# A change to a kernel

A Trainium2 kernel in Tile. Each change is traced through the code before it is run; then its result is given, and at the end why.

## The inputs

From the reference program:

~~~python
D_MODEL = 1024
BATCH = 1
SEQ = 1024
DEPTH = 1
N_MIXERS = 2
FNET_GROUPS = 8
FNET_GROUP_DIM = D_MODEL // FNET_GROUPS
DIFF_HEADS = 8
DK = D_MODEL // (2 * DIFF_HEADS)
DV = 2 * DK
QK_WIDTH = DIFF_HEADS * 2 * DK
V_WIDTH = DIFF_HEADS * DV
Q_BLOCK = 128
ALIBI_MAX_BIAS = 8.0
D_FF = 2816
CONV_WIDTH = 3
LN_EPS = 1e-5
ALPHA = (2.0 * DEPTH) ** 0.25
BETA = (8.0 * DEPTH) ** -0.25
kernel_name = "hybrid_fnet_diffattn_encoder"
_drawn_inputs = setup_inputs
def setup_inputs(seed: int = 0) -> dict:
    key = jax.random.key(seed)
    keys = iter(jax.random.split(key, 64))
    def nrm(shape, scale):
        return jax.random.normal(next(keys), shape, jnp.float32) * scale
    def gain(n):
        return 1.0 + nrm((n,), 0.02)
    d = {}
    d["x"] = nrm((BATCH, SEQ, D_MODEL), 1.0)
    d["c"] = nrm((BATCH, D_MODEL), 1.0)
    def ada(prefix):
        d[prefix + "ada_w"] = nrm((D_MODEL, 6 * D_MODEL), 0.5 * D_MODEL ** -0.5)
        d[prefix + "ada_b"] = nrm((6 * D_MODEL,), 0.01)
    def ln(name):
        d[name + "_g"] = gain(D_MODEL)
        d[name + "_b"] = nrm((D_MODEL,), 0.01)
    def ffn(prefix):
        d[prefix + "ffn_w_up"] = nrm((D_MODEL, 2 * D_FF), BETA * D_MODEL ** -0.5)
        d[prefix + "ffn_conv_w"] = nrm((CONV_WIDTH, 2 * D_FF), CONV_WIDTH ** -0.5)
        d[prefix + "ffn_conv_b"] = nrm((2 * D_FF,), 0.01)
        d[prefix + "ffn_w_down"] = nrm((D_FF, D_MODEL), BETA * D_FF ** -0.5)
    ada("l0_")
    d["l0_fnet_w_out"] = nrm((D_MODEL, D_MODEL), BETA * D_MODEL ** -0.5)
    ln("l0_ln_mix")
    ffn("l0_")
    ln("l0_ln_ffn")
    ada("l1_")
    w_qk = nrm((D_MODEL, 2 * QK_WIDTH), D_MODEL ** -0.5)
    w_v = nrm((D_MODEL, V_WIDTH), BETA * D_MODEL ** -0.5)
    d["l1_attn_w_in"] = jnp.concatenate([w_qk, w_v], axis=1)
    d["l1_attn_lambda_q1"] = nrm((DK,), 0.1)
    d["l1_attn_lambda_k1"] = nrm((DK,), 0.1)
    d["l1_attn_lambda_q2"] = nrm((DK,), 0.1)
    d["l1_attn_lambda_k2"] = nrm((DK,), 0.1)
    d["l1_attn_subln_g"] = gain(DV)
    d["l1_attn_w_out"] = nrm((V_WIDTH, D_MODEL), BETA * V_WIDTH ** -0.5)
    ln("l1_ln_mix")
    ffn("l1_")
    ln("l1_ln_ffn")
    return d
def setup_inputs(seed=0):
    import zlib
    import numpy as np
    out = dict(_drawn_inputs(seed))
    spreads = {}
    factors = {'l0_ada_b': 8.0,
     'l0_ln_mix_g': 7.338,
     'l0_ln_mix_b': 14.852,
     'l0_ffn_conv_b': 64.0,
     'l0_ln_ffn_g': 8.004,
     'l0_ln_ffn_b': 16.336,
     'l0_ffn_w_up': 3.813,
     'l0_ffn_conv_w': 3.782,
     'l0_ffn_w_down': 3.751}
    for name, (base, spread) in spreads.items():
        noise = np.random.default_rng([zlib.crc32(name.encode()), seed]).standard_normal(out[name].shape)
        drawn = base * np.exp(spread * noise) if base else spread * noise
        out[name] = __import__('jax').numpy.asarray(drawn.astype(out[name].dtype))
    for name, factor in factors.items():
        out[name] = (out[name] * factor).astype(out[name].dtype)
    return out
~~~

## The kernel

This version passes the check below.

~~~python
import math
from contextlib import ExitStack
import concourse.bass as bass
import concourse.tile as tile
from concourse import mybir
from concourse._compat import with_exitstack
F32 = mybir.dt.float32
F32R = mybir.dt.float32r
AF = mybir.ActivationFunctionType
ALU = mybir.AluOpType
MS = bass.MemoryType
S = 1024
D = 1024
F = 2816
NB = F // 128
KT = D // 128
ALPHA = 2.0 ** 0.25
EPS = 1e-5
HALF_DC = 0.5 * S / math.sqrt(S * 128.0)
IN_NAMES = (
    "x", "xm", "c", "ada_w", "ada_b", "ada_b2", "w_ab", "w_ny", "mix_g", "mix_b", "w_up", "cw",
    "w_down", "ffn_g", "ffn_b", "dft_seq", "dft_ch", "ny_ch", "ny_mask", "ident",
)
@with_exitstack
def encoder_layer(ctx: ExitStack, tc: tile.TileContext, I, out: bass.AP):
    nc = tc.nc
    act, dve, pool, pe, sp = nc.scalar, nc.vector, nc.gpsimd, nc.tensor, nc.sync
    cp = ctx.enter_context(tc.tile_pool(name="cp", bufs=1))
    sm = ctx.enter_context(tc.tile_pool(name="sm", bufs=6))
    big = ctx.enter_context(tc.tile_pool(name="big", bufs=1))
    dram = ctx.enter_context(tc.tile_pool(name="dram", bufs=1, space=MS.DRAM))
    def slot(i, shape, dt, name):
        return big.tile([128] + list(shape), dt, tag=f"s{i}", name=name)
    x1d = dram.tile([S, D], F32, name="x1d")
    gd = dram.tile([NB, 128, S], F32, name="gd")
    def split(hi, lo, src):
        act.activation(hi, src, AF.Copy)
        dve.tensor_tensor(lo, src, hi, ALU.subtract)
    mhalf = cp.tile([128, 1], F32, name="mhalf")
    pool.memset(mhalf, -0.5)
    ccol = cp.tile([128, KT], F32, name="ccol")
    sp.dma_start(ccol, I["c"])
    pairs = ((0, 4), (2, 6), (1, 5), (3, 7))
    xt = [None] * 8
    for pr in pairs:
        for t in pr[::-1]:
            xt[t] = slot(t, [D], F32, f"x{t}")
            sp.dma_start(xt[t], I["x"][128 * t : 128 * t + 128, :])
    stage_c1 = []
    for i in range(3):
        r = slot(36 + i, [2, 512], F32, f"c1raw{i}")
        sp.dma_start(r, I["dft_seq"][i])
        stage_c1.append(r)
    sel = cp.tile([128, 4, 128], F32, name="sel")
    pool.memset(sel, 0.0)
    for i in range(4):
        pool.memset(sel[32 * i : 32 * i + 1, i, :], 1.0)
    ca = cp.tile([128, KT], F32, name="ca")
    act.activation(ca, ccol, AF.Silu)
    cb = cp.tile([128, KT, 32], F32, name="cb")
    dve.tensor_copy(cb, ca.unsqueeze(2).broadcast_to([128, KT, 32]))
    psA = tc.tile_pool(name="psA", bufs=1, space=MS.PSUM)
    ps = psA.__enter__()
    def bank(i, name, shape=(512,)):
        return ps.tile([128] + list(shape), F32, tag=f"b{i}", name=name)
    mod_r, mod_c = {}, {}
    n_aw = [0]
    def ada_load(sec, part=0, parts=1):
        n = 1024 // parts
        abt = cp.tile([128, 256], F32, tag="abt", bufs=2, name=f"abt{sec}_{part}")
        sp.dma_start(abt[:, : n // 4], I["ada_b"][sec] if parts == 1 else I["ada_b2"][sec, part])
        ws = []
        c0 = 1024 * sec + n * part
        for i in range(KT // parts):
            w = slot((31, 32, 33, 34, 35, 47)[n_aw[0] % (6 if sec < 2 else 3)], [parts, n], F32, f"aw{sec}_{part}_{i}")
            n_aw[0] += 1
            rows = I["ada_w"][128 * parts * i : 128 * parts * (i + 1), c0 : c0 + n]
            sp.dma_start(w, rows.rearrange("(k p) n -> p k n", p=128))
            ws += [w[:, k, :] for k in range(parts)]
        return abt, ws, n // 4, f"{sec}_{part}"
    def ada_mm(sec, loaded, col=None):
        abt, ws, q, nm = loaded
        pm = bank(7, f"ada{nm}", (q,))
        for kt in range(KT):
            for g in range(4):
                pe.matmul(pm[32 * g : 32 * g + 32, :], cb[:, kt, :], ws[kt][:, q * g : q * g + q],
                          start=(kt == 0), stop=(kt == KT - 1), tile_position=(0, 32 * g))
        dve.tensor_tensor(abt[:, :q], pm, abt[:, :q], ALU.add)
        mod_r[sec] = abt
        if col is not None:
            nb_ = q // 128
            pt = bank(7, f"adat{nm}", (nb_, 128))
            for b in range(nb_):
                pe.transpose(pt[:, b, :], abt[:, 128 * b : 128 * b + 128], ident)
            dve.tensor_copy(col.rearrange("p (i b) -> p i b", b=nb_), pt.rearrange("p b (i r) -> p i b r", r=32)[:, :, :, 0])
    def row_bcast(sec, dst, get_bank):
        for h in range(2):
            pb = get_bank(f"bc{sec}_{h}")
            for q in range(2):
                pe.matmul(pb[:, 256 * q : 256 * q + 256], sel[:, 2 * h + q, :], mod_r[sec], start=True, stop=True)
            act.activation(dst[:, 512 * h : 512 * h + 512], pb, AF.Copy)
    SH1, SC1, G1, SH2, SC2, G2 = range(6)
    ident = cp.tile([128, 128], F32, name="ident")
    sp.dma_start(ident, I["ident"])
    sc1 = cp.tile([128, 8], F32, name="sc1")
    sc1r = cp.tile([128, 8], F32, name="sc1r")
    for part in range(2):
        cs = slice(4 * part, 4 * part + 4)
        ada_mm(SC1, ada_load(SC1, part, 2), sc1r[:, cs])
        dve.tensor_scalar(sc1[:, cs], sc1r[:, cs], 1.0, None, ALU.add)
    sh1 = cp.tile([128, 8], F32, name="sh1")
    dch = slot(45, [512], F32, "dch")
    sp.dma_start(dch, I["dft_ch"])
    nyr = slot(44, [8, 128], F32, "nyr")
    sp.dma_start(nyr, I["ny_ch"])
    nym = cp.tile([128, 8], F32, name="nym")
    sp.dma_start(nym, I["ny_mask"])
    ada_mm(SH1, ada_load(SH1), sh1)
    shpm = cp.tile([128, 8, 2], F32, name="shpm")
    for k, sgn in ((0, 1.0), (1, -1.0)):
        dve.tensor_scalar(shpm[:, :, k], sh1, sgn * HALF_DC, None, ALU.mult)
    bh = [slot(8 + 2 * t, [D], F32R, f"bh{t}") for t in range(4)]
    bl = [slot(9 + 2 * t, [D], F32R, f"bl{t}") for t in range(4)]
    eh = [[slot(16 + 4 * t + 2 * q, [D], F32R, f"eh{q}{t}") for t in range(2)] for q in range(2)]
    el = [[slot(17 + 4 * t + 2 * q, [D], F32R, f"el{q}{t}") for t in range(2)] for q in range(2)]
    n_f = [0]
    def fold_split(name, a, b, op, h, l, cs):
        v = slot(39 + n_f[0] % 5, [512], F32, f"f{name}_{cs.start}")
        n_f[0] += 1
        dve.tensor_tensor(v, a[:, cs], b[:, cs], op)
        split(h[:, cs], l[:, cs], v)
    for t, t4 in pairs:
        ve = sm.tile([128, 2], F32, tag="ve2", name=f"vea{t}")
        mu = sm.tile([128, 2], F32, tag="mu2", name=f"mua{t}")
        if t in (0, 2):
            junk = slot(46, [D], F32, f"junk{t}")
            su = sm.tile([128, 2], F32, tag="su2", name=f"sua{t}")
            act.activation(junk, xt[t4], AF.Copy, accum_out=su[:, 0:1])
            dve.tensor_scalar(mu[:, 1:2], su[:, 0:1], -1.0 / D, None, ALU.mult)
            act.activation(junk, xt[t4], AF.Square, bias=mu[:, 1:2], accum_out=su[:, 1:2])
            dve.tensor_scalar(ve[:, 1:2], su[:, 1:2], 1.0 / D, EPS, ALU.mult, ALU.add)
            todo = ((0, t),)
        else:
            todo = ((1, t4), (0, t))
        for i, tt in todo:
            st = sm.tile([128, 2, 6], F32, tag="st", name=f"sta{tt}")
            for q in range(2):
                dve.bn_stats(st[:, q, :], xt[tt][:, 512 * q : 512 * q + 512])
            mv = sm.tile([128, 2], F32, tag="mv", name=f"mva{tt}")
            dve.bn_aggr(mv, st)
            dve.tensor_scalar(ve[:, i : i + 1], mv[:, 1:2], EPS, None, ALU.add)
            dve.tensor_scalar(mu[:, i : i + 1], mv[:, 0:1], -1.0, None, ALU.mult)
        rs = sm.tile([128, 2], F32, tag="rs2", name=f"rsa{t}")
        pool.tensor_tensor(rs, ve, mhalf.broadcast_to([128, 2]), ALU.pow)
        nb = sm.tile([128, 2], F32, tag="nb2", name=f"nba{t}")
        dve.tensor_tensor(nb, mu, rs, ALU.mult)
        act.activation(xt[t4], xt[t4], AF.Identity, scale=rs[:, 1:2], bias=nb[:, 1:2])
        if t == 3:
            dve.tensor_scalar(xt[t], xt[t], rs[:, 0:1], nb[:, 0:1], ALU.mult, ALU.add)
        else:
            act.activation(xt[t], xt[t], AF.Identity, scale=rs[:, 0:1], bias=nb[:, 0:1])
    c1h, c1l = [], []
    for i in range(3):
        h = slot(25 + 2 * i, [2, 512], F32R, f"c1h{i}")
        l = slot(26 + 2 * i, [2, 512], F32R, f"c1l{i}")
        split(h, l, stage_c1[i])
        c1h.append(h)
        c1l.append(l)
    dch_hl = slot(24, [2, 512], F32R, "dch_hl")
    dch_h, dch_l = dch_hl[:, 0], dch_hl[:, 1]
    nyt = slot(48, [8, 128], F32R, "nyt")
    for c0 in (0, 512):
        cs = slice(c0, c0 + 512)
        for t, t4 in pairs:
            fold_split(f"b{t}", xt[t], xt[t4], ALU.subtract, bh[t], bl[t], cs)
        for t, t4 in pairs:
            dve.tensor_tensor(xt[t][:, cs], xt[t][:, cs], xt[t4][:, cs], ALU.add)
        for p in (0, 1):
            for q, op in ((0, ALU.add), (1, ALU.subtract)):
                fold_split(f"e{q}{p}", xt[p], xt[p + 2], op, eh[q][p], el[q][p], cs)
    split(dch_h, dch_l, dch)
    act.activation(nyt, nyr, AF.Copy)
    w_raw = {}
    w_slots = ((35, 46), (47, 6), (25, 26), (27, 28))
    e_slots = (45, 34, 30, 46)
    def w_load(gp):
        a = slot(w_slots[gp][0], [D], F32, f"wa{gp}")
        b = slot(w_slots[gp][1], [D], F32, f"wb{gp}")
        sp.dma_start(a, I["w_ab"][0, :, gp, :])
        sp.dma_start(b, I["w_ab"][1, :, gp, :])
        w_raw[gp] = (a, b)
    g1 = slot(7, [D], F32, "g1")
    ada_mm(G1, ada_load(G1))
    row_bcast(G1, g1, lambda n: bank(7, n))
    w_load(0)
    w_load(1)
    P_t, Q_t = [None] * 4, [None] * 4
    zn = cp.tile([128, 128], F32R, name="zn")
    pool.memset(zn.bitcast(F32), 0.0)
    dcs = cp.tile([128, 8, 2], F32, name="dcs")
    u5 = cp.tile([128, 2, 8], F32R, name="u5")
    pN = bank(6, "pN")
    n_o = [0]
    def hl3(ps_ap, hi_l, lo_l, hi_r, lo_r, first, last):
        pe.matmul(ps_ap, hi_l, hi_r, start=first, stop=False)
        pe.matmul(ps_ap, hi_l, lo_r, start=False, stop=False)
        pe.matmul(ps_ap, lo_l, hi_r, start=False, stop=last)
    def obank(name):
        n_o[0] += 1
        return bank(n_o[0] % 4, name)
    def mm_odd(c):
        cs = slice(128 * c, 128 * c + 128)
        po = obank(f"po{c}")
        for i, t in enumerate((0, 2, 1, 3)):
            hl3(po, bh[t][:, cs], bl[t][:, cs], c1h[t // 2][:, t % 2, :], c1l[t // 2][:, t % 2, :], i == 0, i == 3)
        return po
    def mm_even(c):
        cs = slice(128 * c, 128 * c + 128)
        pv = obank(f"pe{c}")
        for q in range(2):
            fs = slice(256 * q, 256 * q + 256)
            for t in range(2):
                hl3(pv[:, fs], eh[q][t][:, cs], el[q][t][:, cs], c1h[2][:, t, fs], c1l[2][:, t, fs], t == 0, t == 1)
        return pv
    def odd(u):
        return u.rearrange("p (h i r) -> p h i r", h=2, r=2)[:, :, :, 1]
    def even(u):
        return u.rearrange("p (h i r) -> p r h i", h=2, r=4)[:, 0:4:2]
    uv = {}
    LOOK = 1
    pos_ = {c: mm_odd(c) for c in range(LOOK)}
    for c in range(8):
        pv = mm_even(c)
        po = pos_.pop(c)
        uh = slot(2 * (c % 3), [1024], F32R, f"uh{c}")
        ul = slot(2 * (c % 3) + 1, [1024], F32R, f"ul{c}")
        po_v = po.rearrange("p (h i) -> p h i", h=2)
        pv_v = pv.rearrange("p (q h i) -> p q h i", q=2, h=2)
        sc = sc1[:, c : c + 1]
        act.activation(odd(uh), po_v, AF.Identity, scale=sc)
        dve.scalar_tensor_tensor(odd(ul), po_v, sc, odd(uh), ALU.mult, ALU.subtract)
        for q in range(2):
            act.activation(even(uh)[:, q], pv_v[:, q], AF.Identity, scale=sc)
            dve.scalar_tensor_tensor(even(ul)[:, q], pv_v[:, q], sc, even(uh)[:, q], ALU.mult, ALU.subtract)
        dve.scalar_tensor_tensor(dcs[:, c, :], pv[:, 0:256:128], sc, shpm[:, c, :], ALU.mult, ALU.add)
        dve.tensor_copy(uh[:, 0:1], dcs[:, c, 0:1])
        dve.tensor_tensor(ul[:, 0:1], dcs[:, c, 0:1], uh[:, 0:1], ALU.subtract)
        uv[c] = (uh, ul)
        if c + LOOK < 8:
            pos_[c + LOOK] = mm_odd(c + LOOK)
        for k, u in enumerate((uh, ul)):
            pe.matmul(pN, nyt[:, c, :], u[:, 0:512], start=(c == 0 and k == 0), stop=(c == 7 and k == 1))
        if c % 2 == 0:
            continue
        gp = c // 2
        pp = bank(4, f"pp{gp}")
        pq = bank(5, f"pq{gp}")
        for dst, base, rng in ((pp, 0, slice(0, 512)), (pq, 256, slice(512, 1024))):
            for e in range(2):
                uh, ul = uv[2 * gp + e]
                ls = slice(base + 128 * e, base + 128 * e + 128)
                hl3(dst, dch_h[:, ls], dch_l[:, ls], uh[:, rng], ul[:, rng], e == 0, e == 1)
        P_t[gp] = slot(36 + gp, [2, 512], F32R, f"P{gp}")
        Q_t[gp] = slot(40 + gp, [2, 512], F32R, f"Q{gp}")
        split(P_t[gp][:, 0, :], P_t[gp][:, 1, :], pp)
        pool.memset(Q_t[gp][:, :, 0:1].bitcast(F32), 0.0)
        split(Q_t[gp][:, 0, 1:512], Q_t[gp][:, 1, 1:512], pq[:, 1:512])
    w_load(2)
    w_load(3)
    alt = cp.tile([128, 128], F32R, name="alt")
    act.activation(alt, nyt[:, 0, 0:1].broadcast_to([128, 128]), AF.Copy)
    W = {}
    for gp in range(4):
        a, b = w_raw[gp]
        e = slot(e_slots[gp], [D], F32, f"we{gp}")
        pool.tensor_tensor(e, a, b, ALU.add)
        pool.tensor_tensor(a, a, b, ALU.subtract)
        for k, w in ((0, e), (1, a)):
            pool.tensor_tensor(w, w, g1, ALU.mult)
            h = slot(8 + 4 * gp + 2 * k, [D], F32R, f"wh{gp}_{k}")
            l = slot(9 + 4 * gp + 2 * k, [D], F32R, f"wl{gp}_{k}")
            split(h, l, w)
            W[gp, k] = (h, l)
    zt = slot(34, [2, 4, 128], F32R, "zt")
    pool.memset(zt.bitcast(F32), 0.0)
    split(u5[:, 0, :], u5[:, 1, :], dcs[:, :, 1])
    p5 = bank(4, "p5", (4,))
    for e in range(2):
        ls = slice(128 * e, 128 * e + 128)
        hl3(p5, dch_h[:, ls], dch_l[:, ls], u5[:, 0, e::2], u5[:, 1, e::2], e == 0, e == 1)
    split(zt[:, 0, :, 0], zt[:, 1, :, 0], p5)
    p8 = bank(5, "p8", (8,))
    for k in range(2):
        pe.matmul(p8, alt, u5[:, k, :], start=(k == 0), stop=(k == 1))
    n5 = cp.tile([128, 1], F32, name="n5")
    n5j = cp.tile([128, 8], F32, name="n5j")
    dve.scalar_tensor_tensor(n5j, p8, 1.0, nym, ALU.mult, ALU.mult, accum_out=n5)
    nyk = slot(44, [512], F32R, "nyk")
    for dst, src in ((nyk, pN), (zn[:, 0:1], n5)):
        act.activation(dst, src, AF.Copy)
        dve.tensor_tensor(dst[64:72], src[64:72], dst[64:72], ALU.subtract)
    wr = slot(6, [D], F32, "wnr")
    sp.dma_start(wr, I["w_ny"])
    dve.tensor_tensor(wr, wr, g1, ALU.mult)
    wn = slot(24, [D], F32R, "wn")
    act.activation(wn, wr, AF.Copy)
    dve.tensor_tensor(wn[32:40], wr[32:40], wn[32:40], ALU.subtract)
    sh2 = cp.tile([128, 8], F32, name="sh2")
    ada_mm(SH2, ada_load(SH2), sh2)
    sc2 = cp.tile([128, 8], F32, name="sc2")
    sc2r = cp.tile([128, 8], F32, name="sc2r")
    ada_mm(SC2, ada_load(SC2), sc2r)
    dve.tensor_scalar(sc2, sc2r, 1.0, None, ALU.add)
    mixg = slot(47, [D], F32, "mixg")
    sp.dma_start(mixg, I["mix_g"])
    mixb = slot(46, [D], F32, "mixb")
    sp.dma_start(mixb, I["mix_b"])
    h2t = [slot(k, [S], F32, f"h2t{k}") for k in range(KT)]
    def inv_std(ss, name):
        ve = sm.tile([128, 1], F32, tag="ve", name=f"ve_{name}")
        dve.tensor_scalar(ve, ss, 1.0 / D, EPS, ALU.mult, ALU.add)
        rs = sm.tile([128, 1], F32, tag="rs", name=f"rs_{name}")
        pool.tensor_tensor(rs, ve, mhalf, ALU.pow)
        return rs
    for n_t, t in enumerate((1, 2, 3, 0)):
        ts_ = slice(128 * t, 128 * t + 128)
        xr = []
        for m, src in ((0, I["x"]), (1, I["xm"])):
            v = slot(25 + (2 * n_t + m) % 3, [D], F32, f"xr{t}_{m}")
            sp.dma_start(v, src[ts_, :])
            xr.append(v)
        if n_t == 2:
            l_g2 = ada_load(G2)
        s_ = [slot(28 + (2 * n_t + m) % 3, [D], F32, f"s{t}_{m}") for m in range(2)]
        sums = [sm.tile([128, 2], F32, tag=f"sum{m}", name=f"sum{t}_{m}") for m in range(2)]
        for h in range(2):
            hs = slice(512 * h, 512 * h + 512)
            pa = bank((4 * n_t + 2 * h) % 6, f"A{t}_{h}")
            pb = bank((4 * n_t + 2 * h + 1) % 6, f"B{t}_{h}")
            for gp in range(4):
                hl3(pa, P_t[gp][:, 0, ts_], P_t[gp][:, 1, ts_], W[gp, 0][0][:, hs], W[gp, 0][1][:, hs], gp == 0, False)
            pe.matmul(pa, nyk[:, ts_], wn[:, hs], start=False, stop=True)
            for gp in range(4):
                hl3(pb, Q_t[gp][:, 0, ts_], Q_t[gp][:, 1, ts_], W[gp, 1][0][:, hs], W[gp, 1][1][:, hs],
                    gp == 0, gp == 3 and t > 0)
            if t == 0:
                for gp in range(4):
                    hl3(pb, zt[:, 0, gp, :], zt[:, 1, gp, :], W[gp, 0][0][:, hs], W[gp, 0][1][:, hs], False, False)
                pe.matmul(pb, zn, wn[:, hs], start=False, stop=True)
            for m in range(2):
                dve.scalar_tensor_tensor(xr[m][:, hs], xr[m][:, hs], ALPHA, pa, ALU.mult, ALU.add)
                dve.scalar_tensor_tensor(s_[m][:, hs], pb, (-1.0, 1.0)[m], xr[m][:, hs], ALU.mult, ALU.add,
                                         accum_out=sums[m][:, h : h + 1])
        for m in range(2):
            nm = f"m{t}_{m}"
            x1 = s_[m]
            nmu = sm.tile([128, 1], F32, tag="nmu", name=f"nmu{nm}")
            dve.tensor_scalar(nmu, sums[m][:, 0:1], sums[m][:, 1:2], -1.0 / D, ALU.add, ALU.mult)
            ss = sm.tile([128, 1], F32, tag="ss", name=f"ss{nm}")
            act.activation(xr[m], x1, AF.Square, bias=nmu, accum_out=ss)
            rs = inv_std(ss, nm)
            dve.scalar_tensor_tensor(x1, x1, nmu, mixg, ALU.add, ALU.mult)
            sx = sm.tile([128, 1], F32, tag="sx", name=f"sx{nm}")
            dve.scalar_tensor_tensor(x1, x1, rs, mixb, ALU.mult, ALU.add, accum_out=sx)
            pool.dma_start(x1d[512 * m + 128 * t : 512 * m + 128 * t + 128, :], x1)
            nmu2 = sm.tile([128, 1], F32, tag="nmu2", name=f"nmv{nm}")
            dve.tensor_scalar(nmu2, sx, -1.0 / D, None, ALU.mult)
            hh = slot((35, 48)[m], [D], F32, f"h{nm}")
            ss2 = sm.tile([128, 1], F32, tag="ss2", name=f"st{nm}")
            act.activation(hh, x1, AF.Square, bias=nmu2, accum_out=ss2)
            rs2 = inv_std(ss2, "h" + nm)
            nb = sm.tile([128, 1], F32, tag="nb", name=f"nb{nm}")
            dve.tensor_tensor(nb, nmu2, rs2, ALU.mult)
            act.activation(hh, x1, AF.Identity, scale=rs2, bias=nb)
            for q in range(2):
                pt = bank(6 + q, f"tr{nm}_{q}", (4, 128))
                for b in range(4):
                    k = 4 * q + b
                    pe.transpose(pt[:, b, :], hh[:, 128 * k : 128 * k + 128], ident)
                for b in range(4):
                    k = 4 * q + b
                    if m == 0:
                        parts = [(h2t[k][:, ts_], pt[:, b, :])]
                    elif t == 0:
                        parts = [(h2t[k][:, 512:513], pt[:, b, 0:1]), (h2t[k][:, 897:1024][:, ::-1], pt[:, b, 1:128])]
                    else:
                        parts = [(h2t[k][:, 897 - 128 * t : 1025 - 128 * t][:, ::-1], pt[:, b, :])]
                    for dst, src in parts:
                        if b % 2:
                            act.activation(dst, src, AF.Identity, scale=sc2[:, k : k + 1], bias=sh2[:, k : k + 1])
                        else:
                            dve.tensor_scalar(dst, src, sc2[:, k : k + 1], sh2[:, k : k + 1], ALU.mult, ALU.add)
    T_slots = list(range(8, 24)) + list(range(36, 44)) + [24, 44, 25, 26]
    B = {(kh, ph): [h2t[4 * kh + q][:, 512 * ph : 512 * ph + 512] for q in range(4)] for kh in range(2) for ph in range(2)}
    ops = {}
    def t_op(name, n, pieces):
        hi, lo = [], []
        for i in range(2):
            h = slot(T_slots[4 * n + 2 * i], [2, 512], F32R, f"T{name}h{i}")
            l = slot(T_slots[4 * n + 2 * i + 1], [2, 512], F32R, f"T{name}l{i}")
            for q in range(2):
                split(h[:, q, :], l[:, q, :], pieces[2 * i + q])
                hi.append(h[:, q, :])
                lo.append(l[:, q, :])
        ops[name] = (hi, lo)
    def comb(name, x, y, op, sl):
        out_ = []
        for i in range(2):
            v = slot(sl + i, [2, 512], F32, f"{name}_{i}")
            for q in range(2):
                pool.tensor_tensor(v[:, q, :], x[2 * i + q], y[2 * i + q], op)
                out_.append(v[:, q, :])
        return out_
    cw = cp.tile([128, NB, 2, 4], F32, name="cw")
    sp.dma_start(cw, I["cw"])
    raws = {}
    def up_load(j):
        sl = (45, 27) if j == 0 else ((29, 30) if j % 2 else (27, 28))
        raws[j] = []
        for q in range(2):
            r = slot(sl[q], [4, 256], F32, f"wu{j}_{q}")
            sp.dma_start(r, I["w_up"][j, q])
            raws[j].append(r)
    up_load(0)
    up_load(1)
    raw0 = raws[0]
    a0 = {}
    for n, (kh, v) in enumerate(((0, 0), (0, 1), (1, 0), (1, 1))):
        o = slot(T_slots[24 + n], [2, 4, 128], F32R, f"a0_{n}")
        split(o[:, 0], o[:, 1], raw0[kh][:, :, 128 * v : 128 * v + 128])
        a0[kh, v] = o
    t_op("B11", 0, B[0, 0])
    t_op("B21", 1, B[1, 0])
    ada_mm(G2, l_g2)
    t_op("B12", 5, B[0, 1])
    t_op("B22", 2, B[1, 1])
    psA.__exit__(None, None, None)
    psb = ctx.enter_context(tc.tile_pool(name="psB", bufs=8, space=MS.PSUM))
    def gated(j, u_v, u_g):
        tv = []
        for v, u in ((0, u_v), (1, u_g)):
            tt = slot(3 + (2 * j + v) % 3, [S], F32, f"t{j}_{v}")
            w = cw[:, j, v, :]
            act.activation(tt, u, AF.Identity, scale=w[:, 1:2], bias=w[:, 3:4])
            dve.scalar_tensor_tensor(tt[:, 1:S], u[:, 0 : S - 1], w[:, 0:1], tt[:, 1:S], ALU.mult, ALU.add)
            dve.scalar_tensor_tensor(tt[:, 0 : S - 1], u[:, 1:S], w[:, 2:3], tt[:, 0 : S - 1], ALU.mult, ALU.add)
            tv.append(tt)
        act.activation(tv[1], tv[1], AF.Gelu)
        gg = u_g
        dve.tensor_tensor(gg[:, 0:513], tv[0][:, 0:513], tv[1][:, 0:513], ALU.mult)
        dve.tensor_tensor(gg[:, 513:1024][:, ::-1], tv[0][:, 513:1024], tv[1][:, 513:1024], ALU.mult)
        pool.dma_start(gd[j], gg)
    u0 = []
    acc0 = {}
    for ph in range(2):
        for v in range(2):
            acc = psb.tile([128, 512], F32, tag="x", name=f"x0_{ph}{v}")
            for kh in range(2):
                o = a0[kh, v]
                th, tl = ops[("B11", "B12", "B21", "B22")[2 * kh + ph]]
                for kt in range(4):
                    hl3(acc, o[:, 0, kt, :], o[:, 1, kt, :], th[kt], tl[kt], kh == 0 and kt == 0, kh == 1 and kt == 3)
            acc0[ph, v] = acc
    T1 = comb("T1", B[0, 1], B[0, 0], ALU.subtract, 31)
    T2 = comb("T2", B[1, 1], T1, ALU.subtract, 33)
    t_op("T2", 4, T2)
    t_op("T1", 3, T1)
    T3 = comb("T3", B[1, 1], B[0, 1], ALU.subtract, 31)
    T4 = comb("T4", T2, B[1, 0], ALU.subtract, 46)
    t_op("T3", 5, T3)
    t_op("T4", 6, T4)
    for v in range(2):
        u = slot(v, [S], F32, f"u0_{v}")
        for ph in range(2):
            act.activation(u[:, 512 * ph : 512 * ph + 512], acc0[ph, v], AF.Copy)
        u0.append(u)
    gated(0, u0[0], u0[1])
    A_slots = [33, 34, 35, 45, 46, 47, 48]
    for j in range(1, NB):
        if j > 1:
            up_load(j)
        raw = raws[j]
        A11, A21 = raw[0][:, :, 0:128], raw[0][:, :, 128:256]
        A12, A22 = raw[1][:, :, 0:128], raw[1][:, :, 128:256]
        S12 = slot(31, [2, 4, 128], F32, f"S12_{j}")
        S34 = slot(32, [2, 4, 128], F32, f"S34_{j}")
        S1, S2, S3, S4 = S12[:, 0], S12[:, 1], S34[:, 0], S34[:, 1]
        pool.tensor_tensor(S1, A21, A22, ALU.add)
        pool.tensor_tensor(S2, S1, A11, ALU.subtract)
        pool.tensor_tensor(S3, A11, A21, ALU.subtract)
        pool.tensor_tensor(S4, A12, S2, ALU.subtract)
        def product(n, a, tname):
            o = slot(A_slots[n], [2, 4, 128], F32R, f"a{j}_{n}")
            split(o[:, 0], o[:, 1], a)
            acc = psb.tile([128, 512], F32, tag="x", name=f"x{j}_{n}")
            th, tl = ops[tname]
            for kt in range(4):
                hl3(acc, o[:, 0, kt, :], o[:, 1, kt, :], th[kt], tl[kt], kt == 0, kt == 3)
            return acc
        if j == NB - 1:
            g2 = slot(27, [D], F32, "g2")
            row_bcast(G2, g2, lambda n: psb.tile([128, 512], F32, tag="x", name=n))
        p12 = slot(6, [2, 512], F32, f"p12_{j}")
        u34 = slot(7, [2, 512], F32, f"u34_{j}")
        p1, u2, u3, u4 = p12[:, 0], p12[:, 1], u34[:, 0], u34[:, 1]
        uv_ = slot((2 * j) % 3, [S], F32, f"uv{j}")
        ug_ = slot((2 * j + 1) % 3, [S], F32, f"ug{j}")
        x = product(0, A11, "B11")
        act.activation(p1, x, AF.Copy)
        x = product(1, S2, "T2")
        dve.tensor_tensor(u2, x, p1, ALU.add)
        x5 = product(2, S1, "T1")
        dve.tensor_tensor(u4, x5, u2, ALU.add)
        x = product(3, A12, "B21")
        dve.tensor_tensor(uv_[:, 0:512], x, p1, ALU.add)
        x = product(4, S3, "T3")
        dve.tensor_tensor(u3, x, u2, ALU.add)
        dve.tensor_tensor(ug_[:, 512:], x5, u3, ALU.add)
        x = product(5, S4, "B22")
        dve.tensor_tensor(uv_[:, 512:], x, u4, ALU.add)
        x = product(6, A22, "T4")
        dve.tensor_tensor(ug_[:, 0:512], u3, x, ALU.subtract)
        gated(j, uv_, ug_)
    psc = psb
    bt = [T_slots[4 * n + i] for n in (0, 4, 3, 1, 5, 2) for i in range(4)]
    wd_slots = bt[:22]
    wd = [None] * NB
    w_hi, w_lo, g_pair = {}, {}, {}
    hi_slots, lo_slots = (45, 46, 47, 48), (29, 30, 25, 26)
    n_w = [0]
    def w_split(k, c0):
        i = n_w[0] % 4
        n_w[0] += 1
        h = slot(hi_slots[i], [D], F32R, f"wdh{c0}_{k}")
        l = slot(lo_slots[i], [D], F32R, f"wdl{c0}_{k}")
        split(h, l, wd[k])
        w_hi[k], w_lo[k] = h, l
    def g_split(k, c0):
        i = (k // 2) % 2
        raw = slot(33 + i, [2, 512], F32, f"gr{c0}_{k}")
        sp.dma_start(raw, gd[k : k + 2, :, c0 : c0 + 512].rearrange("k p c -> p k c"))
        gh = slot((28, 31)[i], [2, 512], F32R, f"gh{c0}_{k}")
        gl = slot((32, 35)[i], [2, 512], F32R, f"gl{c0}_{k}")
        split(gh, gl, raw)
        for q in range(2):
            g_pair[k + q] = (gh[:, q, :], gl[:, q, :])
    def w_load_down(k):
        w = slot(wd_slots[k], [D], F32, f"wd{k}")
        sp.dma_start(w, I["w_down"][128 * k : 128 * k + 128, :])
        pool.tensor_tensor(w, w, g2, ALU.mult)
        wd[k] = w
    for k in range(4):
        w_load_down(k)
    TAIL = 4
    for half in range(2):
        c0 = 512 * half
        acc = [[psc.tile([128, 512], F32, tag="x", name=f"o{half}_{m}_{h}") for h in range(2)] for m in range(4)]
        def mm(m, h, k):
            ms, hs = slice(128 * m, 128 * m + 128), slice(512 * h, 512 * h + 512)
            hl3(acc[m][h], g_pair[k][0][:, ms], g_pair[k][1][:, ms], w_hi[k][:, hs], w_lo[k][:, hs], k == 0, k == NB - 1)
        for k in range(NB):
            if k % 2 == 0:
                g_split(k, c0)
            if half == 0 and k + 4 < NB:
                w_load_down(k + 4)
            w_split(k, c0)
            if k < NB - TAIL:
                for m in range(4):
                    for h in range(2):
                        mm(m, h, k)
        if half == 0:
            ffg = slot(44, [D], F32, "ffg")
            sp.dma_start(ffg, I["ffn_g"])
            ffb = slot(24, [D], F32, "ffb")
            sp.dma_start(ffb, I["ffn_b"])
        for m in range(4):
            row = slice(c0 + 128 * m, c0 + 128 * m + 128)
            nm = f"f{half}{m}"
            xr = slot((4 * half + m) % 2, [D], F32, f"xf{nm}")
            sp.dma_start(xr, x1d[row, :])
            s_ = slot(2 + (4 * half + m) % 3, [D], F32, f"s{nm}")
            st = sm.tile([128, 2, 6], F32, tag="st", name=f"st{nm}")
            for h in range(2):
                hs = slice(512 * h, 512 * h + 512)
                for k in range(NB - TAIL, NB):
                    mm(m, h, k)
                dve.scalar_tensor_tensor(s_[:, hs], xr[:, hs], ALPHA, acc[m][h], ALU.mult, ALU.add)
                dve.bn_stats(st[:, h, :], s_[:, hs])
            mv = sm.tile([128, 2], F32, tag="mv", name=f"mv{nm}")
            dve.bn_aggr(mv, st)
            ve = sm.tile([128, 1], F32, tag="ve", name=f"ve{nm}")
            dve.tensor_scalar(ve, mv[:, 1:2], EPS, None, ALU.add)
            rs = sm.tile([128, 1], F32, tag="rs", name=f"rs{nm}")
            pool.tensor_tensor(rs, ve, mhalf, ALU.pow)
            dve.scalar_tensor_tensor(s_, s_, mv[:, 0:1], ffg, ALU.subtract, ALU.mult)
            dve.scalar_tensor_tensor(s_, s_, rs, ffb, ALU.mult, ALU.add)
            sp.dma_start(out[row, :], s_)
def _constants():
    import numpy as np
    scale = 1.0 / math.sqrt(S * 128.0)
    n = np.arange(S // 2)[:, None]
    def cs(k, f):
        return f(2.0 * np.pi * ((n * k[None, :]) % S) / S) * scale
    k1 = np.arange(1, 512, 2)
    odd = np.concatenate([cs(k1, np.cos), cs(k1, np.sin)], 1)
    k0 = np.arange(0, 512, 4)
    c0 = cs(k0, np.cos)
    alt = ((-1.0) ** n[:, 0]) * scale
    dc = 0.5 * (scale + alt)
    ny = 0.5 * (alt - scale)
    c0[:, 0] = dc
    s0 = cs(k0, np.sin)
    s0[:, 0] = ny
    k2 = np.arange(2, 512, 4)
    even = np.concatenate([c0, s0, cs(k2, np.cos), cs(k2, np.sin)], 1)[:256]
    dft_odd = odd.reshape(4, 128, 512).transpose(1, 0, 2)
    dft_even = even.reshape(2, 128, 512).transpose(1, 0, 2)
    d = np.arange(128)[:, None]
    j = np.arange(64)[None, :]
    ang = 2.0 * np.pi * ((d * j) % 128) / 128.0
    ch = np.zeros((128, 2, 2, 128))
    for e in range(2):
        ch[:, 0, e, 64 * e : 64 * e + 64] = np.cos(ang)
        ch[:, 1, e, 64 * e : 64 * e + 64] = np.sin(ang)
    nyc = np.zeros((128, 8, 128))
    for g in range(8):
        for r in (0, 32, 64):
            nyc[:, g, r + g] = (-1.0) ** np.arange(128)
    nym = np.zeros((128, 8))
    for g in range(8):
        nym[[g, 32 + g, 64 + g], g] = 1.0
    f = np.float32
    seq = np.stack([dft_odd[:, 0:2], dft_odd[:, 2:4], dft_even])
    return {
        "dft_seq": np.ascontiguousarray(seq, f),
        "dft_ch": np.ascontiguousarray(ch.reshape(128, 512), f),
        "ny_ch": np.ascontiguousarray(nyc, f),
        "ny_mask": np.ascontiguousarray(nym, f),
        "ident": np.eye(128, dtype=f),
    }
def _order():
    return list(range(513)) + list(range(1023, 512, -1))
def arrange(i):
    import numpy as np
    def rows(v):
        return np.ascontiguousarray(np.broadcast_to(v, (128, v.shape[0])))
    x = i["x"][0]
    wo = i["l0_fnet_w_out"].reshape(8, 128, D)
    wa = wo[:, 0:64]
    wb = np.zeros_like(wa)
    wb[:, 1:] = wo[:, :64:-1]
    w_ab = np.stack([w.reshape(4, 128, D).transpose(1, 0, 2) for w in (wa, wb)])
    w_ny = np.zeros((128, D), wo.dtype)
    for r in (0, 32, 64):
        w_ny[r : r + 8] = wo[:, 64]
    wu = i["l0_ffn_w_up"].reshape(2, 4, 128, 2, NB, 128)
    cw = np.concatenate([i["l0_ffn_conv_w"], i["l0_ffn_conv_b"][None]], 0).reshape(4, 2, NB, 128)
    a = {
        "x": x,
        "xm": x[_order()[512:]],
        "c": i["c"].reshape(KT, 128).T,
        "ada_w": i["l0_ada_w"],
        "ada_b": np.repeat(i["l0_ada_b"].reshape(6, 4, 256), 32, axis=1),
        "ada_b2": np.repeat(i["l0_ada_b"].reshape(6, 2, 4, 128), 32, axis=2),
        "w_ab": w_ab,
        "w_ny": w_ny,
        "mix_g": rows(i["l0_ln_mix_g"]),
        "mix_b": rows(i["l0_ln_mix_b"]),
        "w_up": wu.transpose(4, 0, 2, 1, 3, 5).reshape(NB, 2, 128, 4, 256),
        "cw": cw.transpose(3, 2, 1, 0),
        "w_down": i["l0_ffn_w_down"],
        "ffn_g": rows(i["l0_ln_ffn_g"]),
        "ffn_b": rows(i["l0_ln_ffn_b"]),
    }
    a.update(_constants())
    return {k: np.ascontiguousarray(a[k]) for k in IN_NAMES}
def kernel(**inputs):
    import numpy as _np
    import concourse.bacc as _bacc
    import concourse.tile as _tile
    from concourse.bass_utils import run_bass_kernel_spmd as _run
    arrays = arrange({k: _np.asarray(v) for k, v in inputs.items()})
    nc = _bacc.Bacc("TRN2", target_bir_lowering=False, num_devices=1)
    aps = {
        k: nc.dram_tensor(f"in_{k}_dram", a.shape, mybir.dt.from_np(a.dtype), kind="ExternalInput").ap()
        for k, a in arrays.items()
    }
    out = nc.dram_tensor("out_0_dram", (S, D), F32, kind="ExternalOutput").ap()
    with _tile.TileContext(nc, schedule_with_timeline_sim=True) as tc:
        encoder_layer(tc, aps, out)
    r = _run(nc, [{f"in_{k}_dram": a for k, a in arrays.items()}], core_ids=[0])
    return r.results[0]["out_0_dram"][_order()].reshape(1, S, D)
~~~

## The check

Each version is built for the chip and then run in the instruction-level simulator with its race detector on. The run must end, and the outputs must be finite and agree with the reference within bounds. A version can fail by a data race, a semaphore race, a deadlock, NaN or inf, wrong values, a read of memory that it has not written, or a refusal by the build. The simulator fills memory that was never written with NaN and refuses most reads of bytes that still belong to an earlier tile. Tile gives a tile its slot at its first write; tiles of one tag take their slots in the order in which the code first writes them, while other ready work may be reordered; a deadlock over slots is found when the kernel is built.

## Change 1, to the kernel above

~~~diff
--- before.py
+++ after.py
@@ -78,9 +78,9 @@
             sp.dma_start(w, rows.rearrange("(k p) n -> p k n", p=128))
             ws += [w[:, k, :] for k in range(parts)]
         return abt, ws, n // 4, f"{sec}_{part}"
-    def ada_mm(sec, loaded, col=None):
+    def ada_mm(sec, loaded, col=None, bk=7):
         abt, ws, q, nm = loaded
-        pm = bank(7, f"ada{nm}", (q,))
+        pm = bank(bk, f"ada{nm}", (q,))
         for kt in range(KT):
             for g in range(4):
                 pe.matmul(pm[32 * g : 32 * g + 32, :], cb[:, kt, :], ws[kt][:, q * g : q * g + q],
@@ -351,6 +351,8 @@
                 dve.scalar_tensor_tensor(xr[m][:, hs], xr[m][:, hs], ALPHA, pa, ALU.mult, ALU.add)
                 dve.scalar_tensor_tensor(s_[m][:, hs], pb, (-1.0, 1.0)[m], xr[m][:, hs], ALU.mult, ALU.add,
                                          accum_out=sums[m][:, h : h + 1])
+        if n_t == 3:
+            ada_mm(G2, l_g2, bk=4)
         for m in range(2):
             nm = f"m{t}_{m}"
             x1 = s_[m]
@@ -431,7 +433,6 @@
         a0[kh, v] = o
     t_op("B11", 0, B[0, 0])
     t_op("B21", 1, B[1, 0])
-    ada_mm(G2, l_g2)
     t_op("B12", 5, B[0, 1])
     t_op("B22", 2, B[1, 1])
     psA.__exit__(None, None, None)
@@ -521,80 +522,214 @@
         x = product(6, A22, "T4")
         dve.tensor_tensor(ug_[:, 0:512], u3, x, ALU.subtract)
         gated(j, uv_, ug_)
-    psc = psb
-    bt = [T_slots[4 * n + i] for n in (0, 4, 3, 1, 5, 2) for i in range(4)]
-    wd_slots = bt[:22]
-    wd = [None] * NB
-    w_hi, w_lo, g_pair = {}, {}, {}
-    hi_slots, lo_slots = (45, 46, 47, 48), (29, 30, 25, 26)
-    n_w = [0]
-    def w_split(k, c0):
-        i = n_w[0] % 4
-        n_w[0] += 1
-        h = slot(hi_slots[i], [D], F32R, f"wdh{c0}_{k}")
-        l = slot(lo_slots[i], [D], F32R, f"wdl{c0}_{k}")
-        split(h, l, wd[k])
-        w_hi[k], w_lo[k] = h, l
-    def g_split(k, c0):
-        i = (k // 2) % 2
-        raw = slot(33 + i, [2, 512], F32, f"gr{c0}_{k}")
-        sp.dma_start(raw, gd[k : k + 2, :, c0 : c0 + 512].rearrange("k p c -> p k c"))
-        gh = slot((28, 31)[i], [2, 512], F32R, f"gh{c0}_{k}")
-        gl = slot((32, 35)[i], [2, 512], F32R, f"gl{c0}_{k}")
-        split(gh, gl, raw)
-        for q in range(2):
-            g_pair[k + q] = (gh[:, q, :], gl[:, q, :])
-    def w_load_down(k):
-        w = slot(wd_slots[k], [D], F32, f"wd{k}")
-        sp.dma_start(w, I["w_down"][128 * k : 128 * k + 128, :])
-        pool.tensor_tensor(w, w, g2, ALU.mult)
-        wd[k] = w
-    for k in range(4):
-        w_load_down(k)
-    TAIL = 4
-    for half in range(2):
-        c0 = 512 * half
-        acc = [[psc.tile([128, 512], F32, tag="x", name=f"o{half}_{m}_{h}") for h in range(2)] for m in range(4)]
-        def mm(m, h, k):
-            ms, hs = slice(128 * m, 128 * m + 128), slice(512 * h, 512 * h + 512)
-            hl3(acc[m][h], g_pair[k][0][:, ms], g_pair[k][1][:, ms], w_hi[k][:, hs], w_lo[k][:, hs], k == 0, k == NB - 1)
-        for k in range(NB):
-            if k % 2 == 0:
-                g_split(k, c0)
-            if half == 0 and k + 4 < NB:
-                w_load_down(k + 4)
-            w_split(k, c0)
-            if k < NB - TAIL:
-                for m in range(4):
-                    for h in range(2):
-                        mm(m, h, k)
-        if half == 0:
-            ffg = slot(44, [D], F32, "ffg")
-            sp.dma_start(ffg, I["ffn_g"])
-            ffb = slot(24, [D], F32, "ffb")
-            sp.dma_start(ffb, I["ffn_b"])
-        for m in range(4):
-            row = slice(c0 + 128 * m, c0 + 128 * m + 128)
-            nm = f"f{half}{m}"
-            xr = slot((4 * half + m) % 2, [D], F32, f"xf{nm}")
-            sp.dma_start(xr, x1d[row, :])
-            s_ = slot(2 + (4 * half + m) % 3, [D], F32, f"s{nm}")
-            st = sm.tile([128, 2, 6], F32, tag="st", name=f"st{nm}")
-            for h in range(2):
-                hs = slice(512 * h, 512 * h + 512)
-                for k in range(NB - TAIL, NB):
-                    mm(m, h, k)
-                dve.scalar_tensor_tensor(s_[:, hs], xr[:, hs], ALPHA, acc[m][h], ALU.mult, ALU.add)
-                dve.bn_stats(st[:, h, :], s_[:, hs])
+    NK = NB // 2
+    PAIRS = [(k, min(2, NK - k)) for k in range(0, NK, 2)]
+    NP = len(PAIRS)
+    T_n = [T_slots[4 * n : 4 * n + 4] for n in range(7)]
+    bq = {
+        (0, 0): T_n[0] + T_n[4][:2],
+        (1, 0): T_n[4][2:] + T_n[3],
+        (0, 1): T_n[1] + T_n[5][:2],
+        (1, 1): T_n[5][2:] + T_n[2],
+    }
+    Bq = {}
+    n_g = [0]
+    raw_g, Sg = {}, {}
+    def w_load(kh, nh, i, slots=None):
+        k, n = PAIRS[i]
+        w = slot((slots or bq[kh, nh])[i], [n, 512], F32, f"wd{kh}{nh}_{k}{'r' if slots else ''}")
+        r0 = 128 * (NK * kh + k)
+        sp.dma_start(w, I["w_down"][r0 : r0 + 128 * n, 512 * nh : 512 * nh + 512].rearrange("(k p) n -> p k n", p=128))
+        Bq[kh, nh, i] = w
+    def g_load(mh, kh, i, dst=None):
+        k, n = PAIRS[i]
+        n_g[0] += 1
+        g = dst if dst is not None else slot((33, 34, 47, 48)[n_g[0] % 4 - 1], [n, 512], F32, f"gr{n_g[0]}")
+        k0 = NK * kh + k
+        sp.dma_start(g, gd[k0 : k0 + n, :, 512 * mh : 512 * mh + 512].rearrange("k p c -> p k c"))
+        return g
+    def sub(eng, d, x, y):
+        eng.tensor_tensor(d, x, y, ALU.subtract)
+        return d
+    def load(p, i):
+        if p == 1:
+            w_load(0, 0, i)
+            raw_g[p, i] = g_load(0, 0, i)
+        elif p == 2:
+            w_load(1, 0, i)
+            raw_g[p, i] = g_load(0, 1, i)
+        elif p == 5:
+            w_load(0, 1, i)
+            Sg[i] = slot(bq[1, 0][i], [PAIRS[i][1], 512], F32, f"Sg{i}")
+            g_load(1, 0, i, Sg[i])
+            raw_g[p, i] = g_load(1, 1, i)
+        elif p == 6:
+            w_load(1, 1, i)
+            raw_g[p, i] = g_load(0, 0, i)
+        elif p == 7:
+            raw_g[p, i] = (g_load(0, 0, i), g_load(1, 0, i))
+        elif p == 3:
+            raw_g[p, i] = g_load(0, 1, i)
+        else:
+            w_load(1, 0, i, bq[1, 1])
+            raw_g[p, i] = g_load(1, 1, i, slot(bq[1, 0][i], [PAIRS[i][1], 512], F32, f"gA22_{i}"))
+    def comb(p, i):
+        r = raw_g.pop((p, i))
+        B = {(kh, nh): Bq.get((kh, nh, i)) for kh in range(2) for nh in range(2)}
+        we = dve if i % 2 else pool
+        if p == 1:
+            return r, B[0, 0]
+        if p == 2:
+            return r, B[1, 0]
+        if p == 5:
+            pool.tensor_tensor(Sg[i], Sg[i], r, ALU.add)
+            return Sg[i], sub(we, B[0, 1], B[0, 1], B[0, 0])
+        if p == 6:
+            return sub(pool, Sg[i], Sg[i], r), sub(we, B[0, 1], B[1, 1], B[0, 1])
+        if p == 7:
+            return sub(pool, r[0], r[0], r[1]), sub(we, B[0, 0], B[0, 1], B[0, 0])
+        if p == 3:
+            return sub(pool, r, r, Sg[i]), B[1, 1]
+        return r, sub(pool, B[1, 0], B[0, 1], B[1, 0])
+    fin = bq[0, 0] + bq[0, 1]
+    def operands(p, i, ab):
+        res = []
+        for side in range(2):
+            hs, ls = (((28, 31), (32, 35)), ((45, 46), (29, 30)))[side]
+            h_s, l_s = hs[i % 2], ls[i % 2]
+            if p == 4:
+                if i in (2, 3, 4):
+                    h_s, l_s = fin[2 * (i - 2) + side], fin[6 + 2 * (i - 2) + side]
+                elif i == 5:
+                    h_s, l_s = hs[0], ls[0]
+            h = slot(h_s, [PAIRS[i][1], 512], F32R, f"d{p}_{side}h{i}")
+            l = slot(l_s, [PAIRS[i][1], 512], F32R, f"d{p}_{side}l{i}")
+            split(h, l, ab[side])
+            res += [h, l]
+        return res
+    L, R = slice(0, 512), slice(512, 1024)
+    C = [[slot(c, [D], F32, f"C{hf}_{m}") for m, c in enumerate(sl)] for hf, sl in enumerate(((0, 1, 4, 5), (2, 6, 7, 3)))]
+    xr = {}
+    def x_load(half, m):
+        xr[half, m] = slot((24, 44)[m % 2], [D], F32, f"xf{half}_{m}")
+        r0 = 512 * half + 128 * m
+        sp.dma_start(xr[half, m], x1d[r0 : r0 + 128, :])
+    def store(half, m):
+        r0 = 512 * half + 128 * m
+        pool.dma_start(out[r0 : r0 + 128, :], C[half][m])
+    def evac(p, m, x):
+        c0, c1 = C[0][m], C[1][m]
+        nm = f"f{p}{m}"
+        if p == 1:
+            act.activation(c1[:, L], x, AF.Copy)
+        elif p == 2:
+            dve.tensor_tensor(c0[:, L], x, c1[:, L], ALU.add)
+        elif p == 5:
+            act.activation(c1[:, R], x, AF.Copy)
+        elif p == 6:
+            dve.tensor_tensor(c1[:, L], x, c1[:, L], ALU.add)
+            dve.tensor_tensor(c1[:, R], c1[:, R], c1[:, L], ALU.add)
+        elif p == 3:
+            dve.tensor_tensor(c0[:, R], x, c1[:, R], ALU.add)
+        elif p == 7:
+            dve.tensor_tensor(c1[:, R], x, c1[:, R], ALU.add)
+            dve.tensor_tensor(c1[:, L], x, c1[:, L], ALU.add)
+        elif m < 3:
+            t = slot((33, 34)[m % 2], [D], F32, f"pg{m}")
+            xr[1, m] = t
+            dve.tensor_tensor(t[:, L], x, g2[:, L], ALU.mult)
+            dve.scalar_tensor_tensor(c1[:, L], t[:, L], -1.0, c1[:, L], ALU.mult, ALU.add, accum_out=st1[m][:, 0:1])
+            nmu = sm.tile([128, 1], F32, tag="nmu", name=f"nmu{nm}")
+            dve.tensor_scalar(nmu, st1[m][:, 0:1], st1[m][:, 1:2], -1.0 / D, ALU.add, ALU.mult)
+            normed(1, m, nmu)
+        else:
+            t = slot((33, 34)[m % 2], [512], F32, f"pg{m}")
+            dve.tensor_tensor(t, x, g2[:, L], ALU.mult)
+            dve.tensor_tensor(c1[:, L], c1[:, L], t, ALU.subtract)
+            dve.bn_stats(st1[m][:, 0, :], c1[:, L])
             mv = sm.tile([128, 2], F32, tag="mv", name=f"mv{nm}")
-            dve.bn_aggr(mv, st)
+            dve.bn_aggr(mv, st1[m])
             ve = sm.tile([128, 1], F32, tag="ve", name=f"ve{nm}")
             dve.tensor_scalar(ve, mv[:, 1:2], EPS, None, ALU.add)
             rs = sm.tile([128, 1], F32, tag="rs", name=f"rs{nm}")
             pool.tensor_tensor(rs, ve, mhalf, ALU.pow)
-            dve.scalar_tensor_tensor(s_, s_, mv[:, 0:1], ffg, ALU.subtract, ALU.mult)
-            dve.scalar_tensor_tensor(s_, s_, rs, ffb, ALU.mult, ALU.add)
-            sp.dma_start(out[row, :], s_)
+            dve.scalar_tensor_tensor(c1, c1, mv[:, 0:1], ffg, ALU.subtract, ALU.mult)
+            dve.scalar_tensor_tensor(c1, c1, rs, ffb, ALU.mult, ALU.add)
+            store(1, m)
+    def upper(m):
+        c0, nm = C[0][m], f"fu{m}"
+        x_load(0, m)
+        sx = sm.tile([128, 1], F32, tag="sx", name=f"sx{nm}")
+        pool.tensor_tensor(c0, c0, g2, ALU.mult)
+        dve.scalar_tensor_tensor(c0, xr[0, m], ALPHA, c0, ALU.mult, ALU.add, accum_out=sx)
+        nmu = sm.tile([128, 1], F32, tag="nmu", name=f"nmu{nm}")
+        dve.tensor_scalar(nmu, sx, -1.0 / D, None, ALU.mult)
+        normed(0, m, nmu)
+    def normed(half, m, nmu):
+        c, nm = C[half][m], f"fn{half}{m}"
+        ss = sm.tile([128, 1], F32, tag="ss", name=f"ss{nm}")
+        act.activation(xr[half, m], c, AF.Square, bias=nmu, accum_out=ss)
+        rs = inv_std(ss, nm)
+        nb = sm.tile([128, 1], F32, tag="nb", name=f"nb{nm}")
+        dve.tensor_tensor(nb, nmu, rs, ALU.mult)
+        act.activation(c, c, AF.Identity, scale=rs, bias=nb)
+        pool.tensor_tensor(c, c, ffg, ALU.mult)
+        dve.tensor_tensor(c, c, ffb, ALU.add)
+        store(half, m)
+    st1 = []
+    def lower(m):
+        c1 = C[1][m]
+        x_load(1, m)
+        pool.tensor_tensor(c1, c1, g2, ALU.mult)
+        dve.scalar_tensor_tensor(c1[:, L], xr[1, m][:, L], ALPHA, c1[:, L], ALU.mult, ALU.add)
+        if m < 3:
+            st = sm.tile([128, 2], F32, tag="sum0", name=f"stl{m}")
+            dve.scalar_tensor_tensor(c1[:, R], xr[1, m][:, R], ALPHA, c1[:, R], ALU.mult, ALU.add, accum_out=st[:, 1:2])
+        else:
+            st = sm.tile([128, 2, 6], F32, tag="st", name=f"stl{m}")
+            dve.scalar_tensor_tensor(c1[:, R], xr[1, m][:, R], ALPHA, c1[:, R], ALU.mult, ALU.add)
+            dve.bn_stats(st[:, 1, :], c1[:, R])
+        st1.append(st)
+    order = (1, 2, 5, 6, 3, 7, 4)
+    steps = [(p, i) for p in order for i in range(NP)]
+    ready, loaded, prepared = {}, 0, 0
+    TAIL = {3: 2, 7: 2, 4: 4}
+    acc, late = None, []
+    ctx.enter_context(tc.manual_schedule(engines={mybir.EngineType.SP}))
+    for n, (p, i) in enumerate(steps):
+        while loaded < min(len(steps), n + 4):
+            load(*steps[loaded])
+            loaded += 1
+        while prepared < min(len(steps), n + 2):
+            ready[steps[prepared]] = comb(*steps[prepared])
+            prepared += 1
+        if i == 0:
+            acc = [psb.tile([128, 512], F32, tag="x", name=f"o{p}_{m}") for m in range(4)]
+            late = []
+        if (p, i) == (3, 0):
+            ffg = slot(25, [D], F32, "ffg")
+            sp.dma_start(ffg, I["ffn_g"])
+            ffb = slot(26, [D], F32, "ffb")
+            sp.dma_start(ffb, I["ffn_b"])
+        if p == 4 and 1 <= i <= 4:
+            lower(i - 1)
+        late.append((PAIRS[i], operands(p, i, ready.pop((p, i)))))
+        if p == 7 and 1 <= i <= 4:
+            upper(i - 1)
+        tail = TAIL.get(p, 0)
+        if i < NP - max(tail, 1):
+            todo, final = [late.pop()], False
+        elif i == NP - 1:
+            todo, final = late, True
+        else:
+            continue
+        for m in range(4):
+            ms = slice(128 * m, 128 * m + 128)
+            for (k, kn), (gh, gl, wh, wl) in todo:
+                for q in range(kn):
+                    hl3(acc[m], gh[:, q, ms], gl[:, q, ms], wh[:, q, :], wl[:, q, :], k + q == 0, k + q == NK - 1)
+            if final:
+                evac(p, m, acc[m])
 def _constants():
     import numpy as np
     scale = 1.0 / math.sqrt(S * 128.0)
~~~

### Trace

1. The diff by hunk.
 - `ada_mm` gains `bk=7`; only `pm` uses it, and the transpose bank `pt` stays 7.
 - In the mix loop, at `n_t == 3`, `ada_mm(G2, l_g2, bk=4)` is called after the h loop. It touches PSUM tag b4 and `abt`.
 - The old call after `t_op("B21")` goes.
 - The down projection becomes a seven-product Strassen form. It touches slots 0-7, T_slots, 24-26, 28-35 and 44-48, eight psB "x" buffers, `gd`, `x1d` and `out`, and adds a `manual_schedule` of SP.

2. G2 early. `l_g2` is loaded at n_t == 2 into slots 31-33, all eight tiles rotating over three slots, so the loads wait on matmuls that now come sooner. Bank use at n_t = 3 is (12+2h)%6, which gives 0, 1 for h=0 and 2, 3 for h=1. Bank 4 was last used at n_t=2 (8%6=2, 3, then 4, 5). `pm` of b4 therefore follows A2_1, which is read by the DVE before release. With col None no transpose is made. `mod_r[G2]` is `abt`, tag "abt", bufs 2, and it is the last abt. This closes: b4 is released by the stt that reads pa at t=3.

3. Are the ada weight slots disturbed? Slots 31-33 are next written by comb T1 (31, 32) and T2 (33, 34), after the call in code order. `g2` is made by `row_bcast` at j == 21 in slot 27, and no new slot list contains 27 afterwards (24, 25, 26, 28-35, 44-48). g2 stays alive to the end. Its raw predecessor, up_load at j even (27, 28), ended with j=20; j=21 uses 29, 30. Closed.

4. Pair shapes: NK = 11, PAIRS = (0,2),(2,2),(4,2),(6,2),(8,2),(10,1), NP = 6. T_n: T_n[0]=8-11, [1]=12-15, [2]=16-19, [3]=20-23, [4]=36-39, [5]=40-43, [6]=24, 44, 25, 26. bq(0,0)=8-11,36,37; (1,0)=38,39,20-23; (0,1)=12-15,40,41; (1,1)=42,43,16-19. Each list has six entries. Slots take at most [2,512] F32, 4 KiB, the old size. `w_load` reads rows 128(11kh+k), ending at 2816 for kh=1, k=10, n=1. Bounds hold.

5. Algebra. With A(mh,kh) from gd and B(kh,nh): p1=A11B11, p2=A12B21, p5=(A21+A22)(B12-B11)=S1·T1. p6: Sg becomes S2 = S1-A11, and T2 = B22-T1, written into Bq[0,1]. p7: S3=A11-A21, T3=B22-B12. The code gives `sub(we, B[0, 0], B[0, 1], B[0, 0])`, which is T2-B11 = B22-B12+B11-B11 = B22-B12. Correct. p3: S4=A12-S2, with B22. p4: A22 · (T2-B21).
 Evacuation: C1[L]=p1; C0[L]=p2+p1=C11. C1[R]=p5; C1[L]=U2=p1+p6; C1[R]=U4=U2+p5. p3: C0[R]=p3+U4=C12. p7: C1[R]=U4+p7=C22; C1[L]=U2+p7=U3. p4: C21=U3-p4, as the minus sign has it. C0 is complete after p3, and `upper` runs in p7 while order is 3, 7, 4. Does step 1 of p7 come after evac p3? Yes, p3's evac is at i=5. `lower` runs in p=4, after evac p7. Good.

6. Are B values alive when needed? At p=7 B11 is read from bq(0,0), overwritten in place by T3; afterwards `fin` reuses bq(0,0) and bq(0,1) slots in p=4 operands. B21 (bq(1,0)) is reused by Sg at p=5 load, so B21 is reloaded for p=4 in bq(1,1), whose B22 is last read by p=3 operands (raw split). `load(4,i)` is called up to three steps ahead: load(4,0) at step n=6·6-3, that is p=7 i=3, after p=3. gA22 sits in bq(1,0)[i], where Sg was last read at comb(3,i). Closed.

7. Look-ahead reads. load(5,0) writes Sg0 into slot 38 while B21 pair 0 is there. It is called at n=9 (p2, i=3) and operands(2,0) has been traced at n=6. For general i, load(5,i) comes at n=9+i, and operands(2,i) at 6+i. Closed. At comb(7,i): runs at step 1 ahead, and T1/T2 order: comb(6,i) made T2 in Bq(0,1) and operands(6,i) read it; B22 raw intact. B11 first read raw by operands(1,i) and by comb(5,i). Closed. Sg in place: comb(6,0) is called at step p5 i=5, operands(5,0) earlier. Closed.

8. p=4 fin slots: i=2 uses side0 fin[0]=8, fin[6]=12; side1 fin[1]=9, fin[7]=13. i=3 takes 10, 14, 11, 15; i=4 takes 36, 40, 37, 41. Slot 8 held T3 pair 0, read by operands(7,0). Slots 12-15, 40, 41 hold T2 pairs, last read by comb(4,i). comb(4,0) to comb(4,3) are made by operands(4,2): result goes into B[0,1] or where? `sub(pool, B[1, 0], B[0, 1], B[1, 0])` writes B21r, in bq(1,1). At operands(4,2), slots 12, 13 (pairs 0, 1) are written; comb 0 and 1 are done. At i=3, 14, 15 hold pairs 2, 3; comb(4,3) done. At i=4, 40, 41 hold pairs 4, 5: comb(4,5) is prepared at n for i=4, before operands. Closed. Why fin: late holds i=2..5 with tail 4; todo at i<2 immediate. i=5 uses hs[0]=28,32 / 45,29, last used by i=0, whose matmuls ran. Closed.

9. Tail 2 for p=3, 7: i=4 and 5 are held with alternating slots 0, 1. Distinct. The condition i < NP-2 makes i=4 `continue`. For tail 0, i=5 is final, todo=late with one entry. start at k+q==0 and stop at 10. Closed.

10. Raw g rotation: slots (33,34,47,48)[n_g%4-1]. dst loads also advance n_g. p1, p2 use counters 1-12, all rotated. p5 uses two per i: Sg at 13, 15,..., raw at 14, 16,... index 14%4-1=1 and 16%4-1=-1: slots 34 and 48 alternate only. Loaded three ahead, raw lives from load to comb (two steps). A wait on the older release, with code order: load(5,i+2) after comb(5,i)? At step n load n+3, then comb n+1. So load(n+3) precedes comb(n+2) and comb(n+1). Raw of 5,i+2 shares a slot with 5,i; load of i+2 is at step n=i-1, and comb(5,i) is prepared at step i-1, after it. The slot is given at the DMA's first write, and its release needs comb(5,i), which comes later in code. Does that deadlock? The DMA is on SP, with comb on Pool; only SP order is affected, and SP is now under `manual_schedule`.

11. Is there a cycle? SP blocks on load(5,i+2)'s raw until the Pool add of comb(5,i), which needs raw(5,i) and Sg(i), already issued earlier on SP. Pool itself does not need anything later on SP. No cycle. p=7: two per i, counters consecutive: after p6 (25-30), p7 has 31..42, pairs (47,48),(33,34) alternating; load(7,i+2) waits on operands(7,i), whose data was loaded earlier. In-place sub writes r[0]; releases after split. Operand slots release by matmuls. Fine. In p3 counters 43-48 are loaded before p7 in order (p3: 31-36; p7: 37-48), first p7 pair index 37%4=1: 33, 34. Closed in shape.

12. 33, 34 late: `pg` in p=4 evac follow. `xr` slots 24, 44: upper m=2 load of 24 on SP waits on normed(0,0), which needs evac p3 and ACT. `lower` x_load(1,0) takes 24 after upper(2). xr[1,m] for m=2 reuses 24 after lower(0)'s stt, as normed uses pg instead. Loads of p4 precede on SP. ffg in 25, ffb in 26: T4 operands h (slots 25, 26) last read in product 6. No cycle. `store` is on Pool: DVE makes c before it. Pool in-order: store(0,m) waits for the DVE add; the add needs pool mult ahead of it. Fine.

13. `sm` bufs 6: "sum0" [128,2] reuse matches shape; "st" matches. st1 column 0 is written by p4 evac before `tensor_scalar`; col 1 by lower. bn_stats for m=3 covers both 512 columns. psB: 4 tiles per product, 8 buffers; prior x tiles released by gated reads. Operands' legality: pool works on SBUF only, g2/C/ffg; evac from PSUM on DVE with one PSUM input. For p=7 x is read twice.

14. C slots: C[0]=0,1,4,5, C[1]=2,6,7,3. u slots 0-2, t 3-5, p12/u34 6, 7 of j=21 release after their reads; gd[21] DMA from ug frees its slot. Does gd[k] get written before g_load? Tile tracks DRAM tile dependencies, and SP waits. x1d likewise. First load(1,0) needs slots 8, free after j=21 product 0 (B11 hi). A slots 45-48 and 33-35 release by matmuls. Early loads on SP wait for matmuls that depend on up_load, earlier on SP. Closed.

15. Weighing. Strassen error in the second product stays near fp32, as hi/lo triple products do. The riskiest access is the reuse of slots 12-15, 40, 41 by the p=4 `fin` operands, closed by comb running one step ahead. No fault stands; `manual_schedule` internals are not printed. The forecast is that it passes.

Verdict before the run: it passes the check (chance of passing: 79 in 100).

### Result

The version passed the check.

## Why change 1 passed

A near version deadlocked:

~~~text
DeadlockException: Deadlock detected!
Tile xf1_2_6719 (needed by I-6720, InstDMACopy from kernel.py::616) is waiting for a slot of tag 's24' of pool 'big' (bufs=1); all of that tag's slots are held by xf1_0_6665.
Tile xf1_3_6733 (needed by I-6734, InstDMACopy from kernel.py::616) is waiting for a slot of tag 's44' of pool 'big' (bufs=1); all of that tag's slots are held by xf1_1_6704.
If the tiles on a line above must be live at the same time, raise bufs= for their tag or give some of them another tag.
  line 822, in kernel: with _tile.TileContext(nc, schedule_with_timeline_sim=True) as tc:
~~~

From that version to this one (the hunks that bear on the fault; 2 others are left out):

~~~diff
--- before.py
+++ after.py
@@ -636,12 +636,13 @@
             dve.tensor_tensor(c1[:, L], x, c1[:, L], ALU.add)
         elif m < 3:
-            t = slot((24, 44)[m % 2], [512], F32, f"pg{m}")
-            dve.tensor_tensor(t, x, g2[:, L], ALU.mult)
-            dve.scalar_tensor_tensor(c1[:, L], t, -1.0, c1[:, L], ALU.mult, ALU.add, accum_out=st1[m][:, 0:1])
+            t = slot((33, 34)[m % 2], [D], F32, f"pg{m}")
+            xr[1, m] = t
+            dve.tensor_tensor(t[:, L], x, g2[:, L], ALU.mult)
+            dve.scalar_tensor_tensor(c1[:, L], t[:, L], -1.0, c1[:, L], ALU.mult, ALU.add, accum_out=st1[m][:, 0:1])
             nmu = sm.tile([128, 1], F32, tag="nmu", name=f"nmu{nm}")
             dve.tensor_scalar(nmu, st1[m][:, 0:1], st1[m][:, 1:2], -1.0 / D, ALU.add, ALU.mult)
             normed(1, m, nmu)
         else:
-            t = slot((24, 44)[m % 2], [512], F32, f"pg{m}")
+            t = slot((33, 34)[m % 2], [512], F32, f"pg{m}")
             dve.tensor_tensor(t, x, g2[:, L], ALU.mult)
             dve.tensor_tensor(c1[:, L], c1[:, L], t, ALU.subtract)
~~~

The place most easily broken is the lower half's use of slots 24 and 44. `x_load` puts four `xf1_m` tiles into `(24, 44)[m % 2]`, and `normed` writes its squares into `xr[half, m]`. By code order, all four loads come before the evacuation of product 4.

In the near version `normed(1, 0)` still wrote `xf1_0`. That tile therefore held s24 until `nmu` existed, and `nmu` needs `pg0`. `pg0` also sat in slot 24 and is first written after `xf1_2` in code order. So `xf1_2` waited for `xf1_0`, whose release waited for `pg0`, which had to follow `xf1_2`. The message names the pairs `xf1_2`/`xf1_0` and `xf1_3`/`xf1_1`; the part through `pg` is likely, read from the code.

Here `t = slot((33, 34)[m % 2], [D], ...)` and `xr[1, m] = t` move both the product and the squares to other slots, with a full row for the square. The last reads of `xf1_0` are then the two `scalar_tensor_tensor` lines of `lower(0)`, so `xf1_2` gets s24. `pg2` follows `pg0` in slot 33 after `normed(1, 0)`, which is traced earlier. The rule comes from the stated slot order and the message.

On a chip. No chip run of this version is shown, and a pass in the simulator leaves that open.

The trace in hindsight. The forecast was right. Step 12 decided it: "as normed uses pg instead".

False steps:
- Step 2, "A2_1": bank 4 at n_t = 2 belongs to t = 3, so the tile is `A3_1`.
- Step 11, "p7 has 31..42" and "p3 counters 43-48": p3 has 31-36 and p7 37-48, as its own later parenthesis says.
- Step 12, "Loads of p4 precede on SP": load(4,5) is issued at i = 2, after `lower(0)`. "T4 operands h (slots 25, 26)": 26 is a lo tile.
- Step 13, "prior x tiles released by gated reads": `gated` reads the SBUF tiles `u_v` and `u_g` and no x tile; the x tiles of a product are released by the lines before it that form `p1`, `u2` to `u4`, `uv_` and `ug_`. "evac from PSUM on DVE": `evac` copies products 1 and 5 with `act.activation`.

Step 15 named the `fin` slots as riskiest; they were safe, but the near version broke on slots 24 and 44. Steps 10 and 15 left `manual_schedule` open, and step 15 assumed the Strassen error small; the pass settles both for this build and check.

To carry over. When tiles of a one-buffer tag are loaded ahead of the loop that finishes them, check for a late scratch write into the first tile that depends on another tile of the same tag written after the second load.
